# A change to a kernel

A Trainium2 kernel in raw Bass. Each change is traced through the code before it is run; then its result is given, and at the end why.

## The inputs

From the reference program:

~~~python
D_MODEL = 1024
BATCH = 1
SEQ = 256
DEPTH = 2
GRID_W = 64
CTX_LEN = 256
BLOCK = 128
WINDOW = 128
ROPE_THETA = 10000.0
A_HQ = 8
A_HKV = 2
A_HD = 64
B_H = 4
B_HD = 64
B_VD = 2 * B_HD
C_HQ = 8
C_HKV = 2
C_HD = 128
N_EXPERTS = 16
N_GROUPS = 4
EXPERTS_PER_GROUP = N_EXPERTS // N_GROUPS
TOP_K = 2
D_EXPERT = 512
N_EVEN = (DEPTH + 1) // 2
N_ODD = DEPTH // 2
ALPHA = (2 * DEPTH) ** 0.25
BETA = (8 * DEPTH) ** -0.25
LN_EPS = 1e-5
QK_EPS = 1e-6
SUBLN_EPS = 1e-5
EVEN_SPLITS = (A_HQ * A_HD, A_HKV * A_HD, A_HKV * A_HD, B_H * 2 * B_HD, B_H * 2 * B_HD, B_H * B_VD)
EVEN_IN = sum(EVEN_SPLITS)
EVEN_OUT = A_HQ * A_HD + B_H * B_VD
ODD_SPLITS = (C_HQ * C_HD, C_HKV * C_HD, C_HKV * C_HD)
ODD_IN = sum(ODD_SPLITS)
ODD_OUT = C_HQ * C_HD
DEPTH_2 = 4
N_MIXERS = 3
N_META = 16
NORM_EPS = 1e-6
FOX_HEADS = 16
FOX_HEAD_DIM = D_MODEL // FOX_HEADS
FOX_Q_BLOCK = 128
FOX_IN = 4 * D_MODEL + FOX_HEADS
GLA_HEADS = 4
GLA_DK = D_MODEL // 2 // GLA_HEADS
GLA_GATE_RANK = 16
def setup_inputs(seed=0):
    out = dict(first_inputs(seed))
    for name, value in second_inputs(seed + 1).items():
        if name != "x":
            out[name + "_2"] = value
    return out
def setup_inputs(seed=0):
    import zlib
    import numpy as np
    out = dict(_drawn_inputs(seed))
    spreads = {}
    factors = {'sink_logits': 8.0,
     'lam_k1': 8.0,
     'lam_q2': 5.041,
     'lam_k2': 6.836,
     'subln_g': 5.642,
     'q_norm_g': 8.0,
     'k_norm_g': 8.0,
     'fox_q_gain_2': 8.0,
     'fox_k_gain_2': 8.0,
     'gla_o_gain_2': 4.885,
     'gdn_o_gain_2': 7.314}
    for name, (base, spread) in spreads.items():
        noise = np.random.default_rng([zlib.crc32(name.encode()), seed]).standard_normal(out[name].shape)
        drawn = base * np.exp(spread * noise) if base else spread * noise
        out[name] = jnp.asarray(drawn.astype(out[name].dtype))
    for name, factor in factors.items():
        out[name] = (out[name] * factor).astype(out[name].dtype)
    return out
~~~

## The kernel

This version passes the check below. Parts that the changes do not touch are left out, as marked.

~~~python
from contextlib import ExitStack
import numpy as np
import concourse.bass as bass
from concourse import mybir
F32 = mybir.dt.float32
F32R = mybir.dt.float32r
U32 = mybir.dt.uint32
ACT = mybir.ActivationFunctionType
ALU = mybir.AluOpType
AX_X = mybir.AxisListType.X
P = 128
D = 1024
# ... lines 13 to 35 left out
LEVELS = 7
SMALL_COLS = [
    ("cond", KC * 2), ("b_mod", 96), ("ident", 128), ("ln_g", 32), ("ln_b", 32), ("norm_mix", 32), ("norm_ffn", 32),
# ... lines 39 to 44 left out
    ("levels", LEVELS * 128), ("group_rank", 4), ("expert_rank", 16), ("slots", P), ("entry", 16), ("eps", 6),
# ... lines 46 to 78 left out
def shape_constants():
    c = {}
    i = np.arange(P)
    c["ident"] = np.eye(P, dtype=np.float32)
# ... lines 83 to 95 left out
    c["levels"] = lv.reshape(P, LEVELS * P)
# ... lines 97 to 105 left out
    def mark(self, *name):
        self.n += 1
        self.numbers[name] = self.n
        return 1
    def at(self, *name):
        return self.numbers.get(name, 1)
class Core:
    def __init__(self, nc, ctx, dram, values):
# ... lines 114 to 117 left out
        self.X = self.sbuf("X", [P, KC, T1])
        with ExitStack() as scope:
            self.H = scope.enter_context(nc.sbuf_tensor("H", [P, KC, T1], F32))
# ... lines 121 to 133 left out
            self.room = scope.enter_context(nc.sbuf_tensor("room", [P, self.room_size], F32))
# ... lines 135 to 140 left out
        with ExitStack() as scope:
            def split(name, shape):
                return [scope.enter_context(nc.sbuf_tensor(f"{name}_{part}", shape, F32R)) for part in ("hi", "lo")]
# ... lines 144 to 146 left out
            self.AT = [scope.enter_context(nc.sbuf_tensor(f"act_T_{part}", [P, 2, P], F32R)) for part in ("hi", "lo")]
# ... lines 148 to 198 left out
        at, n = SMALL_AT[name]
        return self.small[0:rows, at:at + n]
    def carve(self, sizes, reserve=0):
        at, out = 0, {}
# ... lines 203 to 219 left out
        at = view.offset - self.room[:].offset
        n = view.shape[2]
        return [self.room_part[:, at + k * n + T.start:at + k * n + T.stop] for k in range(KC)]
    def mod(self, layer, part, k, stream):
        c = layer * 48 + part * 8 + k
# ... lines 225 to 252 left out
    def mark(self, *name):
        return self.count.mark(self.stage, *name)
    def at(self, *name):
        return self.count.at(self.stage, *name)
# ... lines 257 to 262 left out
        self.tensor_done, self.scalar_done, self.vector_done = (x.count.sem for x in (self.pe, self.act, self.dve))
# ... lines 264 to 278 left out
class ModSlots:
    PER_LAYER = 6 * D // WIDE
    SIDE = 4
    def __init__(self, core, first, n, at=None, banks=(4, 5, 7), turned=6):
# ... lines 283 to 334 left out
    def begin(self, dve):
# ... lines 336 to 338 left out
        dve.tensor_reduce(self.pick, c.s("ident").rearrange("p (g s) -> p s g", g=self.SIDE)[:, 0:2, :], AX_X, ALU.add)\
# ... lines 340 to 359 left out
class Modulation(Stage):
# ... lines 361 to 363 left out
    def sync(self, sp):
# ... lines 365 to 367 left out
        sp.dma_start(c.X[:], c.dram["xT"]).then_inc(c.x_in, 16)
# ... lines 369 to 381 left out
class Project(Stage):
# ... lines 383 to 442 left out
    def vector(self, dve):
        c, T = self.c, slice(self.t0, self.t1)
        def lower(s):
            hi, lo = self.slot_parts(s)
            for half in range(2):
                W = slice(half * SLOT // 2, (half + 1) * SLOT // 2)
                dve.wait_ge(c.hi_done, self.L0 + 2 * s + half + 1)
                dve.tensor_tensor(lo[:, W], c.ring[:, (self.g0 + s) % SLOTS, W], hi[:, W].bitcast(F32), ALU.subtract)\
# ... lines 451 to 454 left out
        for k in range(KC):
            dve.wait_ge(self.scalar_done, self.act.at("src", k))
            hi, lo = (p[k][:, T] for p in self.parts)
            dve.tensor_tensor(lo, self.src[:, k, T], hi.bitcast(F32), ALU.subtract)\
# ... lines 459 to 470 left out
def twice(dst):
    return lambda act, ps: act.activation(dst, ps.rearrange("p (g d) -> p g d", g=2).unsqueeze(2).to_broadcast(list(dst.shape)),
# ... lines 473 to 485 left out
class OddHeads(Stage):
# ... lines 487 to 493 left out
        at = min(range(len(EPS)), key=lambda j: abs(EPS[j] / QK_EPS - 1.0))
        self.eps = core.s("eps")[:, at:at + 1]
    def tensor(self, pe):
# ... lines 497 to 508 left out
        for i, x in enumerate(self.rotated):
# ... lines 510 to 515 left out
            if i == 1:
                pe.wait_ge(self.vector_done, self.dve.at("root"))
                pe.wait_ge(self.scalar_done, self.act.at("rs"))
                for h in range(len(self.K)):
                    for q in range(self.SIDE):
                        one = c.s("ident")[:, 32 * q + h:32 * q + h + 1].to_broadcast([P, P])
# ... lines 522 to 569 left out
class HeadRoots(Stage):
# ... lines 571 to 573 left out
        self.heads, self.gain, self.sq, self.root, self.column, self.after, self.mods = heads, gain, sq, root, column, after, mods
        at = min(range(len(EPS)), key=lambda j: abs(EPS[j] * after * after / eps - 1.0))
        self.eps = core.s("eps")[:, at:at + 1]
    def tensor(self, pe):
# ... lines 578 to 588 left out
        for h in range(self.HEADS):
            for q in range(self.SIDE):
                one = c.s("ident")[:, 32 * q + h:32 * q + h + 1].to_broadcast([P, P])
# ... lines 592 to 617 left out
class Attention(Stage):
    def __init__(self, core, items, p, s, pT, cols, mods=None, single=0):
# ... lines 620 to 686 left out
    def tensor(self, pe):
        c, N = self.c, len(self.items)
        ident = c.s("ident")
        for step in range(self.steps_through(3)):
# ... lines 691 to 714 left out
            for i in self.due(step, 2):
                it = self.items[i]
                for m, u in enumerate(self.buffers[i]):
# ... lines 718 to 720 left out
                    for b, (lo, n) in enumerate(self.blocks(it)):
                        tr = pe.transpose(c.ps[0:n, 4 + u, b * P:b * P + it["rows"]],
                                          self.p[0:it["rows"], self.home(i, m), lo:lo + n], ident[0:it["rows"], 0:it["rows"]])
# ... lines 724 to 746 left out
    SECOND_ON_VECTOR = False
    def by_vector(self, i, u):
        return self.SECOND_ON_VECTOR and self.pair(i) and u == 1
# ... lines 750 to 822 left out
    def scalar(self, act):
# ... lines 824 to 851 left out
                    act.wait_ge(self.tensor_done, self.pe.at("turned", i, u))
                    if self.user(i, u) is not None:
                        act.wait_ge(self.tensor_done, self.pe.at("out", self.user(i, u)))
                    act.activation(self.pT[:, u, 0:w], c.ps[:, 4 + u, 0:w], ACT.Copy).then_inc(self.scalar_done, self.act.mark("turned", i, u))
            for i in self.due(step, 3):
                it = self.items[i]
                act.wait_ge(self.tensor_done, self.pe.at("out", i))
                if "quad" in it:
                    for j, x in enumerate(it["out"]):
                        r = 64 * (j % 2)
                        ins = act.activation(x, self.out_ps(i)[r:r + 64, 32 * j:32 * j + META], ACT.Copy)
                else:
                    ins = act.activation(it["out"], self.out_ps(i)[:, 0:it["out"].shape[1]], ACT.Copy)
                ins.then_inc(self.scalar_done, self.act.mark("out", i))
            if self.follow:
                self.ahead_scalar(act, step)
        if self.follow:
# ... lines 869 to 874 stand in the diff
    def masks(self, dve):
        c = self.c
        dve.memset(self.wide, 0.0).then_inc(self.vector_done, self.dve.mark("zeros"))
        dve.tensor_scalar(self.sinks, c.s("sink"), -1.0, None, ALU.mult).then_inc(self.vector_done, self.dve.mark("sinks"))
        dve.wait_ge(self.vector_done, self.dve.at("zeros"))
        window = c.s("window").rearrange("p (q k) -> p q k", q=2)
        for q, at in enumerate((384, 256)):
            ins = dve.tensor_copy(self.wide[:, q, at:at + P], window[:, q, :])
        ins.then_inc(self.vector_done, self.dve.mark("masks"))
        dve.wait_ge(self.vector_done, self.dve.at("masks"))
    def pool(self, pool):
        pool.wait_ge(self.vector_done, self.dve.at("sinks"))
        for i in range(self.single):
            K = self.items[i]["keys"]
            for m in range(2):
                if self.earlier(i, m):
                    pool.wait_ge(self.scalar_done, self.act.at("exp", *self.earlier(i, m)))
                pool.tensor_copy(self.sb[:, self.home(i, m), K:K + 1], self.items[i]["sink"][m]).then_inc(self.sunk.sem, self.sunk.mark(i, m))
class CausalAttention(Attention):
    SECOND_ON_VECTOR = True
# ... lines 895 to 908 left out
class LayerNorm(Stage):
    MEAN, MEANS, SQUARES, ROOTS = 4, 5, 6, 7
    X_SCALAR = {True: (5, 6, 7), False: (0, 1, 2, 3, 4, 5)}
    def __init__(self, core, layer, which, streams, nxt, shift_to=None, mods=None):
# ... lines 913 to 917 left out
        self.layer, self.which, self.streams, self.nxt, self.shift_to = layer, which, streams, nxt, shift_to
# ... lines 919 to 928 left out
    def x_out(self, k):
        at = self.t0 if self.shift_to is None else self.shift_to
        return self.c.X[:, k, at:at + self.tn]
    def quarters(self):
        return [(q, self.t0 + q * self.w) for q in range(4)]
    def z(self, dve, k, y):
        c = self.c
        for st, s0 in self.streams:
            u = slice(s0, s0 + 256)
            ins = dve.scalar_tensor_tensor(c.ACC[:, k, u], y[:, s0 - self.t0:s0 - self.t0 + 256], self.gate(k, st), c.X[:, k, u],
# ... lines 939 to 950 left out
    def spread(self, pe, bank, rows):
        c = self.c
        for q, _ in self.quarters():
            mm = pe.matmul(c.ps[:, bank, q * self.w:(q + 1) * self.w], c.s("ident")[:, 32 * q:32 * q + 1].to_broadcast([P, P]), rows,
# ... lines 955 to 970 left out
    def tail_scalar(self, act):
# ... lines 972 to 998 left out
        if self.shift_to is not None:
            act.activation(c.X[:, :, 0:META], c.s("meta").rearrange("p (k t) -> p k t", k=KC), ACT.Copy)
    def columns_vector(self, dve):
        c = self.c
        if self.nxt:
            layer, part = self.nxt
            at, col = layer * 48 + part * 8, self.layer * 16 + self.which * 8
# ... lines 1006 to 1014 left out
    def tail_vector(self, dve):
# ... lines 1016 to 1018 left out
        for k in range(KC):
            dve.tensor_tensor(c.ACC[:, k, t], c.ACC[:, k, t], c.ps[:, self.MEANS, 0:self.tn], ALU.subtract)\
# ... lines 1021 to 1050 left out
class Router(Stage):
# ... lines 1052 to 1057 left out
    def ahead(self, dve):
        dve.tensor_reduce(self.m["side"], self.c.s("ident").rearrange("p (g h) -> p h g", g=4)[:, 0:16, :], AX_X, ALU.add)\
# ... lines 1060 to 1064 left out
    def tensor(self, pe):
        c, nt, ln = self.c, self.nt, self.behind
        at = SMALL_AT["w_router"][0]
# ... lines 1068 to 1073 left out
        def turn(b):
# ... lines 1075 to 1077 left out
            for k in range(4):
                tr = pe.transpose(c.ps[:, 5 + b % 3, k * P:(k + 1) * P],
                                  c.H[:, 4 * half + k, self.t0 + t * P:self.t0 + (t + 1) * P], c.s("ident"))
# ... lines 1081 to 1103 left out
        for t in range(nt):
            tr = pe.transpose(c.ps[0:16, 1, t * P:(t + 1) * P], self.m["g"][:, t, :], c.s("ident"))
# ... lines 1106 to 1126 left out
    def vector(self, dve):
# ... lines 1128 to 1135 left out
        bias = c.s("b_router").unsqueeze(1).to_broadcast([P, nt, 16])
# ... lines 1137 to 1149 left out
        mxb4 = mx.unsqueeze(2).to_broadcast([P, nt, 4])
        mxb16 = mx.unsqueeze(2).to_broadcast([P, nt, 16])
        step(dve.reduce_max(mx, gv, AX_X))
        step(dve.tensor_tensor(g2v, gv, mxb4, ALU.is_ge))
        step(dve.tensor_tensor(g2v, g2v, c.s("group_rank").unsqueeze(1).to_broadcast([P, nt, 4]), ALU.mult))
        step(dve.reduce_max(mx, g2v, AX_X))
        step(dve.tensor_tensor(g2v, g2v, mxb4, ALU.is_ge))
        member = g2.unsqueeze(2).to_broadcast([P, nt * 4, 4])
        step(dve.tensor_tensor(v, v, member, ALU.mult))
        step(dve.tensor_scalar(g3, g2, -1.0, BIG, ALU.add, ALU.mult))
        step(dve.tensor_tensor(v, v, g3.unsqueeze(2).to_broadcast([P, nt * 4, 4]), ALU.add))
        rank = c.s("expert_rank").unsqueeze(1).to_broadcast([P, nt, 16])
# ... lines 1162 to 1181 left out
        for j in range(2):
            for w in range(2):
                dve.tensor_tensor(words[:, :, j, w, :], picks[j], entry[:, :, j, w].unsqueeze(2).to_broadcast([P, nt, 16]), ALU.mult)
# ... lines 1185 to 1208 left out
class FeedForward(Stage):
    def __init__(self, core, t0, tn, groups, gate, up, down, gates=0):
# ... lines 1211 to 1245 left out
    def at(v, i, per_round):
        return v if i is None else v + i * per_round
# ... lines 1248 to 1274 left out
    def tensor(self, pe):
# ... lines 1276 to 1278 left out
        X = slice(0, tn)
# ... lines 1280 to 1283 left out
        def wide(kind, n, i=None):
            wh, wl = split_slot(kind, n, i, KC)
            for u in range(2):
# ... lines 1287 to 1293 left out
                for k in range(KC):
                    if n == 0 and kind == "G" and u == 0:
                        pe.wait_ge(self.vector_done, self.dve.at("H", k))
                    pe.matmul(out, wh[:, k, M], Hh[:, k, X], start=(k == 0), stop=False)
                    pe.matmul(out, wh[:, k, M], Hl[:, k, X], start=False, stop=False)
                    mm = pe.matmul(out, wl[:, k, M], Hh[:, k, X], start=False, stop=(k == KC - 1))
                mm.then_inc(c.mm_done, 1)
        def down(n, i=None):
            wh, wl = split_slot("D", n, i, 2)
            pe.wait_ge(c.gated_done, self.at(self.a0 + 2 * n + 2, i, 4))
            for j in range(KC):
# ... lines 1305 to 1307 left out
                for k in range(2):
                    ah, al = (a[:, 2 * (n % 2) + k, X] for a in (Ah, Al))
# ... lines 1310 to 1325 left out
    def scalar(self, act):
# ... lines 1327 to 1342 left out
        def gate_row(n, i=None):
# ... lines 1344 to 1348 left out
            row = c.dram["routes"][bass.ds(e, 1), 0:tn].to_broadcast([P, tn])
# ... lines 1350 to 1376 left out
    def vector(self, dve):
        c, tn = self.c, self.tn
        Ah, Al = c.AS
        def lower(kind, n, i=None, halves=(0, 1)):
            p = self.pos(kind, n)
            for half in halves:
# ... lines 1383 to 1385 left out
                dve.tensor_tensor(lo, c.ring[:, (self.g0 + p) % SLOTS, C], hi.bitcast(F32), ALU.subtract)\
                   .then_inc(c.lo_done, 1)
        def gated(n, i=None):
# ... lines 1389 to 1405 left out
            for u in range(2):
                dve.wait_ge(c.mul_done, product(self.ops - 1, u))
                hi = Ah[:, 2 * (n % 2) + u, 0:tn].bitcast(F32)
                dve.tensor_tensor(Al[:, 2 * (n % 2) + u, 0:tn], c.stat[:, u, 0:tn], hi, ALU.subtract)\
# ... lines 1410 to 1416 left out
        for k in range(KC):
            dve.wait_ge(self.scalar_done, self.act.at("H", k))
            dve.tensor_tensor(c.HS[1][:, k, 0:tn], c.H[:, k, self.t0:self.t0 + tn], c.HS[0][:, k, 0:tn].bitcast(F32),
                              ALU.subtract).then_inc(self.vector_done, self.dve.mark("H", k))
# ... lines 1421 to 1445 left out
class Experts(FeedForward):
# ... lines 1447 to 1539 left out
    def gathered_tensor(self, pe):
        c, N = self.c, self.N
        at = self.at
# ... lines 1543 to 1564 left out
        def rows(e, half, i=None):
# ... lines 1566 to 1569 left out
            for k in range(4):
                f = 4 * half + k
                tr = pe.transpose(c.ps[:, self.row_bank(e, half), k * P:(k + 1) * P], c.slot_tokens[:, e % 2, f * P:(f + 1) * P], c.s("ident"))
            tr.then_inc(self.rows_turned, 1)
        def turn(n, i=None):
# ... lines 1575 to 1577 left out
            for u in range(2):
                tr = pe.transpose(c.ps[:, 6, u * P:(u + 1) * P], c.stat[0:C, n % 2, u * P:(u + 1) * P], c.s("ident"))
# ... lines 1580 to 1622 left out
        for t in range(self.nt):
            pe.wait_ge(self.picks_added, t + 1)
            for half in range(2):
                for k in range(4):
                    f = 4 * half + k
                    tr = pe.transpose(c.ps[:, 2 * t + half, k * P:(k + 1) * P], c.token_out[:, 0, t, f * P:(f + 1) * P], c.s("ident"))
                tr.then_inc(self.out_turned, 1)
    def gathered_scalar(self, act):
        c, N, nt, at = self.c, self.N, self.nt, self.at
# ... lines 1632 to 1709 left out
    def gathered_vector(self, dve):
        c, N, nt, at = self.c, self.N, self.nt, self.at
        C = CAPACITY
        def lower(kind, n, i=None):
            p = self.pos(kind, n)
            for half in range(2):
# ... lines 1716 to 1718 left out
                dve.tensor_tensor(lo, c.ring[:, (self.g0 + p) % SLOTS, W], hi.bitcast(F32), ALU.subtract)\
                   .then_inc(c.lo_done, 1)
        def xlo(e, half, i=None):
            dve.wait_ge(self.xe_hi, at(2 * e + half + 1, i, 4))
            hi, lo = (x[:, e % 2, 4 * half:4 * half + 4, :] for x in self.Xe)
            dve.tensor_tensor(lo, c.ps[:, self.row_bank(e, half), :].rearrange("p (k s) -> p k s", k=4), hi.bitcast(F32), ALU.subtract)\
# ... lines 1725 to 1732 left out
        def alo(n, i=None):
            dve.wait_ge(self.ahi_done, at(n + 1, i, 4))
            dve.tensor_tensor(self.aT[1], c.ps[:, 6, 0:WIDE].rearrange("p (k s) -> p k s", k=2), self.aT[0].bitcast(F32), ALU.subtract)\
# ... lines 1736 to 1775 left out
class Normed(Stage):
# ... lines 1777 to 1780 left out
    def split_scalar(self, act):
        c = self.c
        for k in range(KC):
            if self.ready:
                self.ready(act, k)
            act.activation(self.parts[0][k], c.X[:, k, self.T], ACT.Copy, scale=self.gain[:, k:k + 1])\
               .then_inc(self.scalar_done, self.act.mark("hi", k))
            act.activation(self.sq[k], c.X[:, k, self.T], ACT.Square).then_inc(self.scalar_done, self.act.mark("sq", k))
    def split_vector(self, dve):
        for k in range(KC):
            hi, lo = (p[k] for p in self.parts)
            dve.wait_ge(self.scalar_done, self.act.at("hi", k))
            dve.scalar_tensor_tensor(lo, self.c.X[:, k, self.T], self.gain[:, k:k + 1], hi.bitcast(F32), ALU.mult, ALU.subtract)\
# ... lines 1794 to 1819 left out
class Stream:
# ... lines 1821 to 1840 left out
    def lower(self, dve, s, halves=(0, 1)):
        c = self.c
        hi, lo = self.slot_parts(s)
        for half in halves:
            W = slice(half * SLOT // 2, (half + 1) * SLOT // 2)
            dve.wait_ge(c.hi_done, self.L0 + 2 * s + half + 1)
            dve.tensor_tensor(lo[:, W], c.ring[:, (self.g0 + s) % SLOTS, W], hi[:, W].bitcast(F32), ALU.subtract)\
# ... lines 1848 to 1890 left out
class OutNorm(Stream, LayerNorm):
    def __init__(self, core, src, parts, sources, layer, streams, nxt, attention=None):
# ... lines 1893 to 1918 left out
    def split_lo(self, dve, k):
        t = slice(self.t0, self.t0 + self.tn)
        dve.wait_ge(self.scalar_done, self.act.at("hi", k))
        dve.tensor_tensor(self.parts[1][k][:, t], self.src[:, k, t], self.parts[0][k][:, t].bitcast(F32), ALU.subtract)\
# ... lines 1923 to 1943 left out
class NormProject(Stream, Normed):
    def __init__(self, core, gain, sources, items, sq, behind=None, zero=()):
# ... lines 1946 to 1955 left out
    def tensor(self, pe):
        c = self.c
        for i in range(len(self.items)):
# ... lines 1959 to 1963 left out
            if i == 3:
                pe.wait_ge(self.vector_done, self.dve.at("root"))
                for t, (t0, tn) in enumerate(TILES2):
                    mm = pe.matmul(c.ps[0:tn, 5, t:t + 1], self.rs[:, t0:t0 + tn], c.s("ident")[:, 0:1], start=True, stop=True)
# ... lines 1968 to 2012 left out
class FoxProject(NormProject):
# ... lines 2014 to 2022 left out
    def beside_tensor(self, pe, i):
        c, m = self.c, self.m
        n = self.turns.get(i + 2)
        if n is not None:
            pe.wait_ge(self.scalar_done, self.act.at("head square", n))
            if n >= 2:
                pe.wait_ge(self.scalar_done, self.act.at("head root", n - 2))
            pe.matmul(c.ps[:, 6 + n % 2, 0:self.heads[n][0].shape[1]], c.s("ones64"), self.squares[n % 4][:, 0:self.heads[n][0].shape[1]],
                      start=True, stop=True).then_inc(self.tensor_done, self.pe.mark("head sum", n))
        if i == 21:
            for k in range(KC):
                g = k % self.SIDE
                mm = pe.matmul(c.ps[32 * g:32 * g + 32, self.ROOT_BANK, 0:T2], self.wf[:, 16 * k:16 * k + 32], c.X[:, k, 0:T2],
# ... lines 2036 to 2053 left out
    def beside_scalar(self, act, i):
        c, m = self.c, self.m
        n = self.turns.get(i + 3)
        if n is not None:
            x = self.heads[n][0]
            act.wait_ge(*self.moved(n))
            if n >= 4:
                act.wait_ge(self.tensor_done, self.pe.at("head sum", n - 4))
            act.activation(self.squares[n % 4][:, 0:x.shape[1]], x, ACT.Square).then_inc(self.scalar_done, self.act.mark("head square", n))
        n = self.turns.get(i + 1)
        if n is not None:
            tn = self.heads[n][0].shape[1]
            act.wait_ge(self.tensor_done, self.pe.at("head sum", n))
            if n >= 4:
                act.wait_ge(self.vector_done, self.dve.at("head", n - 4))
            scale = self.heads[n][3]
            act.activation(self.roots[n % 4][:, 0:tn], c.ps[:, 6 + n % 2, 0:tn], ACT.Sqrt, bias=self.heads[n][4],
                           scale=1.0 / (64 * scale ** 2)).then_inc(self.scalar_done, self.act.mark("head root", n))
# ... lines 2072 to 2087 left out
    def beside_vector(self, dve, i):
        c, m = self.c, self.m
        if i == 2:
            dve.tensor_reduce(m["pick"], c.s("ident").rearrange("p (g h) -> p h g", g=self.SIDE)[:, 0:16, :], AX_X, ALU.add)\
               .then_inc(self.vector_done, self.dve.mark("pick"))
        n = self.turns.get(i)
        if n is not None:
# ... lines 2095 to 2097 left out
            dve.wait_ge(self.scalar_done, self.act.at("head root", n))
            dve.reciprocal(root, root).then_inc(self.vector_done, self.dve.mark("head root", n))
            dve.wait_ge(self.vector_done, self.dve.at("head root", n))
# ... lines 2101 to 2106 left out
            ins.then_inc(self.vector_done, self.dve.mark("head", n))
# ... lines 2108 to 2117 left out
        if i == 26:
            for t, (t0, tn) in enumerate(TILES2):
                dve.wait_ge(self.scalar_done, self.act.at("log", t))
                dve.scalar_tensor_tensor(m["lf"][0:tn, t, :], m["z"][0:tn, t, :], 0.0, m["w"][0:tn, t, :], ALU.min, ALU.subtract)\
                   .then_inc(self.vector_done, self.dve.mark("log", t))
class AddProject(Stream, Stage):
    def __init__(self, core, src, factor, sources, first, attention=None, spare=None):
# ... lines 2125 to 2138 left out
    def adder(self, k, T):
        return lambda dve, ps: dve.tensor_tensor(self.c.X[:, k, T], self.c.X[:, k, T], ps, ALU.add)
# ... lines 2141 to 2156 left out
    def split_lo(self, dve, k):
        dve.wait_ge(self.scalar_done, self.act.at("hi", k))
        dve.tensor_tensor(self.parts[1][k], self.src[k], self.parts[0][k].bitcast(F32), ALU.subtract)\
# ... lines 2160 to 2181 left out
class SwiGlu(Normed):
# ... lines 2183 to 2187 left out
        room = core.room_part
# ... lines 2189 to 2229 left out
    def at(v, i, per_round):
        return v if i is None else v + i * per_round
# ... lines 2232 to 2352 left out
    def lower(self, dve, kind, n, i=None, halves=(0, 1)):
        c, p = self.c, self.pos(kind, n)
        for half in halves:
# ... lines 2356 to 2358 left out
            dve.tensor_tensor(lo, c.ring[:, (self.g0 + p) % SLOTS, C], hi.bitcast(F32), ALU.subtract)\
# ... lines 2360 to 2362 left out
    def vector(self, dve):
# ... lines 2364 to 2371 left out
        def gated(n, i=None):
# ... lines 2373 to 2385 left out
            for u in range(2):
                done(2, u)
                dve.tensor_tensor(self.A[1][2 * (n % 2) + u], self.gates[u], self.A[0][2 * (n % 2) + u].bitcast(F32), ALU.subtract)\
                   .then_inc(c.gated_done, 1)
        def add(n, js, i=None):
            for j in js:
                dve.wait_ge(c.mm_done, self.at(self.result("D", n) + j + 1, i, 24))
                dve.wait_ge(c.add_done, self.at(self.d0 + 8 * (n - 1) + j + 1, i, 16))
                dve.tensor_tensor(c.X[:, j, T], c.X[:, j, T], c.ps[:, 4 + j % 4, 0:tn], ALU.add).then_inc(c.add_done, 1)
# ... lines 2395 to 2431 left out
class EvenProject(Stream, Stage):
# ... lines 2433 to 2452 left out
    def scalar(self, act):
# ... lines 2454 to 2456 left out
        for k in range(KC):
            for st, t0 in ((0, 0), (1, CTX)):
                ins = act.activation(self.parts[0][k][:, t0:t0 + 256], c.X[:, k, t0:t0 + 256], ACT.Identity,
# ... lines 2460 to 2465 left out
    def modulated(self, eng, k):
        c = self.c
        for st, t0 in ((0, 0), (1, CTX)):
            ins = eng.tensor_scalar(c.H[:, k, t0:t0 + 256], c.X[:, k, t0:t0 + 256], c.mod(0, 1, k, st), c.mod(0, 0, k, st),
                                    ALU.mult, ALU.add)
        return ins
    def vector(self, dve):
# ... lines 2473 to 2476 left out
        for k in range(KC):
# ... lines 2478 to 2483 left out
            dve.tensor_tensor(self.parts[1][k], c.H[:, k, :], self.parts[0][k].bitcast(F32), ALU.subtract)\
# ... lines 2485 to 2492 left out
        for layer, w in enumerate((fox[:, 0], gla, gdn, fox[:, 1])):
            gain = c.s("norm_mix")[:, layer * KC:(layer + 1) * KC].unsqueeze(2).to_broadcast([P, KC, 16])
# ... lines 2495 to 2502 left out
class EvenHeads(Stage):
# ... lines 2504 to 2533 left out
    def vector(self, dve):
# ... lines 2535 to 2554 left out
        dve.tensor_tensor(self.lam[:, 2:3], self.lam[:, 1:2], self.lam[:, 0:1], ALU.subtract)\
# ... lines 2556 to 2565 left out
class Store(Stage):
# ... lines 2567 to 2570 left out
    def sync(self, sp):
        c = self.c
        for k in range(KC):
            self.behind.added(sp, k)
            sp.dma_start(c.dram["outT"][k * P:(k + 1) * P, :], c.X[:, k, META:T2]).then_inc(c.stored, 16)
        sp.wait_ge(c.stored, 16 * KC)
class GlaProject(NormProject):
# ... lines 2578 to 2613 left out
    def beside_tensor(self, pe, i):
        c, m = self.c, self.m
        if i == 0:
            at = SMALL_AT["gla_wa"][0]
            for k in range(KC):
                g = k % 4
                mm = pe.matmul(c.ps[32 * g:32 * g + 32, self.LOW_RANK, 0:T2], c.small[:, at + 16 * k:at + 16 * k + 32],
                               c.X[:, k, 0:T2], start=(k < 4), stop=(k >= 4))
# ... lines 2622 to 2639 left out
        if i == 19:
            pe.wait_ge(self.vector_done, self.dve.at("kept", 4))
            pe.wait_ge(self.vector_done, self.dve.at("rest"))
            for t in range(2):
                t0, tn = TILES2[t]
                for h in range(4):
                    tr = pe.transpose(c.ps[0:tn, 4 + t, h * P:(h + 1) * P], m["KE"][:, h, t0:t0 + tn], c.s("ident"))
# ... lines 2647 to 2678 left out
        if i == 27:
            pe.wait_ge(self.vector_done, self.dve.at("head root"))
            for h in range(4):
                mm = pe.matmul(self.spread(h), c.s("ident")[:, 32 * h:32 * h + 1].to_broadcast([P, P]), m["hr"], start=True, stop=True)
# ... lines 2683 to 2685 left out
    def beside_scalar(self, act, i):
# ... lines 2687 to 2736 left out
        if i == 26:
            act.wait_ge(self.tensor_done, self.pe.at("squares"))
            act.activation(m["hr"], c.ps[:, self.SUMS, 0:T2], ACT.Sqrt, bias=c.s("eps")[:, 3:4], scale=1.0 / 256)\
               .then_inc(self.scalar_done, self.act.mark("head root"))
    def beside_vector(self, dve, i):
# ... lines 2742 to 2745 left out
        if i == 2:
# ... lines 2747 to 2751 left out
            levels = c.s("levels").rearrange("p (l t) -> p l t", l=LEVELS)
            for g in range(4):
                R = slice(32 * g, 32 * g + 32)
                dve.tensor_copy(m["masks"][R, 0, :], c.s("ident")[R, R])
                ins = dve.tensor_copy(m["masks"][R, 1:6, :], levels[R, 0:5, R])
# ... lines 2757 to 2760 left out
        if i == 7:
            dve.wait_ge(self.scalar_done, self.act.at("ln"))
            dve.scalar_tensor_tensor(m["g"], m["b"], 0.0, m["e"], ALU.min, ALU.subtract).then_inc(self.vector_done, self.dve.mark("g"))
# ... lines 2764 to 2769 left out
        if l is not None and l >= 0:
# ... lines 2771 to 2773 left out
            if l <= 3:
                ins = dve.tensor_tensor(e, b, b[:, :, half - 1:half].to_broadcast(list(e.shape)), ALU.subtract)
            else:
                ins = dve.tensor_tensor(e, b, b[:, :, :, half - 1:half].to_broadcast(list(e.shape)), ALU.subtract)
# ... lines 2778 to 2788 left out
        if l is not None and l <= 4:
# ... lines 2790 to 2797 left out
            ins = dve.copy_predicated(m["D"], mask.unsqueeze(1).to_broadcast([P, 8, 32]), bank[:, 0:256].rearrange("p (u t) -> p u t", u=8))
            if l <= 3:
                ins = dve.copy_predicated(m["A0"][0:META], mask[0:META, 0:META].unsqueeze(1).to_broadcast([META, 4, META]),
                                          bank[0:META, 256:256 + 4 * META].rearrange("p (h t) -> p h t", h=4))
            ins.then_inc(self.vector_done, self.dve.mark("kept", l))
        if i == 17:
            for t in range(2):
                t0, tn = TILES2[t]
                b = m["b"][:, :, t0:t0 + tn]
                ins = dve.tensor_tensor(m["KE"][:, :, t0:t0 + tn], b[:, :, tn - 1:tn].to_broadcast([P, 4, tn]), b, ALU.subtract)
# ... lines 2808 to 2816 left out
            dve.tensor_copy(m["S"][0].rearrange("p (a n) -> p a n", a=2), c.ps[:, 6:8, :]).then_inc(self.vector_done, self.dve.mark("state", 0))
# ... lines 2818 to 2821 left out
                ins = dve.scalar_tensor_tensor(m["S"][1][:, H], m["S"][0][:, H], m["ebl"][:, h:h + 1],
                                               c.ps[:, 4 + h // 2, 256 * (h % 2):256 * (h % 2) + 256], ALU.mult, ALU.add)
            ins.then_inc(self.vector_done, self.dve.mark("state", 1))
        for u in self.GATED.get(i, ()):
            if i == 27 and u == 6:
                dve.wait_ge(self.scalar_done, self.act.at("head root"))
                dve.reciprocal(m["hr"], m["hr"]).then_inc(self.vector_done, self.dve.mark("head root"))
# ... lines 2829 to 2832 left out
class GdnProject(NormProject):
# ... lines 2834 to 2853 left out
    def spread_in(self, act, dst, row, n, sem):
        rows = self.spread[row:row + n, :].rearrange("h t -> (h t)").unsqueeze(0).to_broadcast([P, n * T2])
        act.dma_start(dst, rows).then_inc(sem, 16)
    def tap(self, j, u):
        at = (u + 8) % 16 if u < 16 else u
# ... lines 2859 to 2861 left out
    def beside_tensor(self, pe, i):
        c, m = self.c, self.m
        if i == 4:
            at = SMALL_AT["gdn_wab"][0]
            for k in range(KC):
                g = k % self.SIDE
                mm = pe.matmul(c.ps[32 * g:32 * g + 32, self.LOGITS, 0:T2], c.small[:, at + 16 * k:at + 16 * k + 32],
                               c.X[:, k, 0:T2], start=(k < self.SIDE), stop=(k >= KC - self.SIDE))
# ... lines 2870 to 2878 left out
        if i == 13:
            pe.wait_ge(self.vector_done, self.dve.at("g", 2))
            for t, (t0, tn) in enumerate(TILES2):
# ... lines 2882 to 2884 left out
                mm = pe.matmul(c.ps[0:8, self.TURNED, 96 + t0:96 + t0 + tn], m["beta"][0:tn, t, :], c.s("ident")[0:tn, 0:tn],
# ... lines 2886 to 2942 left out
        for j, at in enumerate((12, 20)):
# ... lines 2944 to 2968 left out
    def beside_vector(self, dve, i):
        c, m = self.c, self.m
        if i == 2:
            dve.tensor_reduce(m["pick"], c.s("ident").rearrange("p (g h) -> p h g", g=self.SIDE)[:, 0:16, :], AX_X, ALU.add)\
# ... lines 2973 to 3005 left out
        for j, at in enumerate((13, 21)):
# ... lines 3007 to 3027 left out
class GdnChunk(Stage):
    GROUPS = (range(0, 4), range(4, 8))
    def __init__(self, core, m, t):
# ... lines 3031 to 3033 left out
        self.levels = (self.tn - 1).bit_length()
# ... lines 3035 to 3037 left out
    def psg(self, bank, g, n=None, rows=None):
        return self.c.ps[0:rows or self.tn, bank + g, :].rearrange("p (h t) -> p h t", h=4)[:, :, 0:n or self.tn]
    def head(self, bank, h, n=None):
        return self.c.ps[0:self.tn, bank + h // 4, (h % 4) * P:(h % 4) * P + (n or self.tn)]
    def tensor(self, pe):
        c, m, t0, n = self.c, self.m, self.t0, self.tn
        T, T3 = slice(t0, t0 + n), slice(3 + t0, 3 + t0 + n)
        for h in range(8):
            pe.matmul(self.head(0, h), m["K"][:, h, T3], m["KB"][:, h, T], start=True, stop=True)
            mm = pe.matmul(self.head(2, h), m["K"][:, h, T3], m["Q"][:, h, T3], start=True, stop=True)
        mm.then_inc(self.tensor_done, self.pe.mark("kk"))
        for h in range(8):
            pe.transpose(self.head(4, h, P), m["K"][:, h, T3], c.s("ident"))
            mm = pe.transpose(self.head(6, h, P), m["V"][:, h, T3], c.s("ident"))
        mm.then_inc(self.tensor_done, self.pe.mark("turned"))
        pe.wait_ge(self.vector_done, self.dve.at("part", 0))
        for g, heads in enumerate(self.GROUPS):
            for h in heads:
                mm = pe.matmul(self.head(0, h), m["BT"][0:n, 0, h, 0:n], c.s("ident")[0:n, 0:n], start=True, stop=True)
            mm.then_inc(self.tensor_done, self.pe.mark("BX", 0, g))
        pe.wait_ge(self.scalar_done, self.act.at("vb"))
        if self.t > 0:
            for h in range(8):
                mm = pe.matmul(self.head(6, h, P), m["KBE"][:, h, T], m["S"][:, h, :], start=True, stop=True)
            mm.then_inc(self.tensor_done, self.pe.mark("kS"))
        for l in range(1, self.levels):
            pe.wait_ge(self.vector_done, self.dve.at("part", l))
            for g, heads in enumerate(self.GROUPS):
                pe.wait_ge(self.vector_done, self.dve.at("X", l - 1, g))
                for h in heads:
                    mm = pe.matmul(self.head(0, h), m["BT"][0:n, l % 2, h, 0:n], m["Xm"][0:n, h, 0:n], start=True, stop=True)
                mm.then_inc(self.tensor_done, self.pe.mark("BX", l, g))
# ... lines 3070 to 3076 stand in the diff
            pe.wait_ge(self.vector_done, self.dve.at("X", self.levels - 1, g))
            for h in heads:
                mm = pe.matmul(self.head(2, h, P), m["XT"][0:n, h, 0:n], m["VB"][0:n, h, :], start=True, stop=True)
            mm.then_inc(self.tensor_done, self.pe.mark("vnew", g))
        for g, heads in enumerate(self.GROUPS):
            pe.wait_ge(self.scalar_done, self.act.at("vnew", g))
            for h in heads:
                if self.t > 0:
                    pe.matmul(self.out(h), m["S"][:, h, :], m["QE"][:, h, T], start=True, stop=False)
                mm = pe.matmul(self.out(h), m["VN"][0:n, h, :], m["AT"][0:n, h, 0:n], start=(self.t == 0), stop=True)
            mm.then_inc(self.tensor_done, self.pe.mark("o", g))
            if self.t < 2:
                for h in heads:
                    mm = pe.matmul(c.ps[:, h // 4, (h % 4) * P:(h % 4 + 1) * P], m["KD"][0:n, h, :], m["VN"][0:n, h, :],
                                   start=True, stop=True)
                mm.then_inc(self.tensor_done, self.pe.mark("kv", g))
        if self.last:
# ... lines 3094 to 3101 left out
            for h in range(8):
                row = 32 * (h % 4) + h // 4
                pe.matmul(self.spread(h), c.s("ident")[:, row:row + 1].to_broadcast([P, P]), m["root"], start=True, stop=True)
# ... lines 3105 to 3108 left out
    def vector(self, dve):
        c, m, t0, n = self.c, self.m, self.t0, self.tn
        T = slice(t0, t0 + n)
        dve.tensor_tensor(m["bl"][0:n, :], m["BB"][0:n, :, t0 + n - 1], m["b"][0:n, self.t, :], ALU.subtract).then_inc(self.vector_done, self.dve.mark("bl"))
        for h in range(8):
            dve.tensor_scalar(m["U"][0:n, h, 0:n], m["BB"][0:n, h, T], m["b"][0:n, self.t, h:h + 1], 0.0,
                                         ALU.subtract, ALU.min).then_inc(self.vector_done, self.dve.mark("diff", h))
        dve.wait_ge(self.scalar_done, self.act.at("decay"))
        dve.wait_ge(self.tensor_done, self.pe.at("kk"))
        LT, AT, U = m["LT"][0:n, :, 0:n], m["AT"][0:n, :, 0:n], m["U"][0:n, :, 0:n]
        X, XT, BT = m["Xm"][0:n, :, 0:n], m["XT"][0:n, :, 0:n], m["BT"][0:n, :, :, 0:n]
        levels = c.s("levels").rearrange("p (l t) -> p l t", l=LEVELS)
        ident = c.s("ident")[0:n, 0:n].unsqueeze(1)
        def part(l):
            mask = levels[0:n, l, 0:n].unsqueeze(1).to_broadcast([n, 8, n])
            dve.tensor_tensor(BT[:, l % 2], LT, mask, ALU.mult).then_inc(self.vector_done, self.dve.mark("part", l))
        dve.tensor_tensor(LT, self.psv(0), U, ALU.mult).then_inc(self.vector_done, self.dve.mark("LT"))
        dve.wait_ge(self.vector_done, self.dve.at("LT"))
        part(0)
        dve.tensor_tensor(AT, self.psv(2), U, ALU.mult).then_inc(self.vector_done, self.dve.mark("AT0"))
        dve.wait_ge(self.vector_done, self.dve.at("part", 0))
        dve.tensor_tensor(XT, ident.to_broadcast([n, 8, n]), BT[:, 0], ALU.subtract)
        for g in range(2):
            H = slice(4 * g, 4 * g + 4)
            dve.wait_ge(self.tensor_done, self.pe.at("BX", 0, g))
            dve.tensor_tensor(X[:, H], ident.to_broadcast([n, 4, n]), self.psg(0, g), ALU.subtract)\
               .then_inc(self.vector_done, self.dve.mark("X", 0, g))
        part(1)
        if self.t > 0:
            dve.wait_ge(self.tensor_done, self.pe.at("kS"))
            dve.tensor_tensor(m["VB"][0:n, :, :], m["VB"][0:n, :, :], self.psv(6, P), ALU.subtract).then_inc(self.vector_done, self.dve.mark("r"))
        dve.wait_ge(self.vector_done, self.dve.at("AT0"))
        dve.tensor_tensor(AT, AT, c.s("upto")[0:n, 0:n].unsqueeze(1).to_broadcast([n, 8, n]), ALU.mult)
        if self.last:
            dve.memset(m["column"], 0.0).then_inc(self.vector_done, self.dve.mark("zeros"))
# ... lines 3144 to 3149 stand in the diff
                H = slice(2 * (l - 2), min(2 * (l - 1), 8))
                if l <= 5:
                    o = m["OT"][:, H, 0:t0]
                    dve.scalar_tensor_tensor(o, o, c.s("gdn_og"), m["G"][:, H, 0:t0], ALU.mult, ALU.mult)
            if self.t == 0:
                if l == 1:
                    dve.wait_ge(self.scalar_done, self.act.at("eb"))
                later = slice(n, T2)
                for h in range(8 * (l - 1) // (self.levels - 1), 8 * l // (self.levels - 1)):
                    dve.tensor_tensor(m["QE"][:, h, later], m["Q"][:, h, 3 + n:3 + T2], m["EB"][:, h, later], ALU.mult)
                    dve.tensor_tensor(m["KBE"][:, h, later], m["KB"][:, h, later], m["EB"][:, h, later], ALU.mult)
            for g in range(2):
# ... lines 3162 to 3171 stand in the diff
                dve.wait_ge(self.scalar_done, self.act.at("square", g))
                dve.scalar_tensor_tensor(m["OT"][:, H, t0:t0 + n], self.psg(6, g, n, P), c.s("gdn_og"), m["G"][:, H, t0:t0 + n],
                                         ALU.mult, ALU.mult)
            if self.t == 0:
                dve.wait_ge(self.tensor_done, self.pe.at("kv", g))
                dve.tensor_copy(m["S"][:, 4 * g:4 * g + 4, :], self.psg(0, g, P, P))
            if self.t == 1:
                dve.wait_ge(self.tensor_done, self.pe.at("kv", g))
                for h in heads:
                    dve.scalar_tensor_tensor(m["S"][:, h, :], m["S"][:, h, :], m["EB"][:, h, t0 + n - 1:t0 + n],
                                             self.psg(0, g, P, P)[:, h % 4, :], ALU.mult, ALU.add)
        if self.last:
            dve.wait_ge(self.scalar_done, self.act.at("root"))
            dve.reciprocal(m["root"], m["root"]).then_inc(self.vector_done, self.dve.mark("root"))
    def scalar(self, act):
        c, m, t0, n = self.c, self.m, self.t0, self.tn
        U = m["U"][0:n, :, 0:n]
# ... lines 3189 to 3196 left out
        for h in range(8):
            ins = act.activation(m["VB"][0:n, h, :], self.head(6, h, P), ACT.Copy, scale=m["beta"][0:n, self.t, h:h + 1])
        for h in range(8):
            ins = act.activation(m["KD"][0:n, h, :], self.head(4, h, P), ACT.Copy, scale=m["bl"][0:n, h:h + 1])
# ... lines 3201 to 3203 left out
        for l in range(1, self.levels):
            for g in range(2):
# ... lines 3206 to 3211 left out
                act.activation(U[:, H], self.psg(0, g), ACT.Copy).then_inc(self.scalar_done, self.act.mark("BX", l, g))
        for g in range(2):
            H = slice(4 * g, 4 * g + 4)
            act.wait_ge(self.tensor_done, self.pe.at("vnew", g))
            act.activation(m["VN"][0:n, H, :], self.psg(2, g, P), ACT.Copy).then_inc(self.scalar_done, self.act.mark("vnew", g))
        for g in range(2):
            H = slice(4 * g, 4 * g + 4)
            act.wait_ge(self.tensor_done, self.pe.at("o", g))
            if self.last:
                act.activation(m["SQ"][:, H, t0:t0 + n], self.psg(6, g, n, P), ACT.Square).then_inc(self.scalar_done, self.act.mark("square", g))
            else:
                act.activation(m["OT"][:, H, t0:t0 + n], self.psg(6, g, n, P), ACT.Copy)
# ... lines 3224 to 3349 left out
def fox(c, j, layer, behind, first=0):
# ... lines 3351 to 3363 left out
    at = 16 * KC * j
# ... lines 3365 to 3374 left out
    for h in range(0, 16, 2):
        pair = slice((h // 2) * P, (h // 2 + 1) * P)
        for t, (t0, tn) in enumerate(TILES2):
# ... lines 3378 to 3380 left out
            items.append(dict(
                rows=P, keys=keys, heads=2,
                maps=[[(Q[R, h // 2, t0:t0 + P], KZ[h + o][R, 0:keys]),
                       (c.s("ident")[R, 64 * o + h + o:64 * o + h + o + 1].to_broadcast([64, P]), m["CT"][R, 0:keys])]
# ... lines 3385 to 3388 left out
        if h % 4 == 0 and first == 0:
            four = range(h, h + 4)
            items.append(dict(
                rows=P, keys=META, maps=[[]],
                quad=[[(Q[:, n // 2, 0:32], KZ[n][:, 0:META]), (c.s("ident")[:, n:n + 1].to_broadcast([P, 32]), m["CT"][:, 0:META])]
# ... lines 3394 to 3409 left out
    at = 2 * quarter
# ... lines 3411 to 3422 left out
def gdn(c, layer, behind):
# ... lines 3424 to 3429 left out
    m["Xm"], m["LT"], m["XT"] = (x[:, :, T2:T2 + P] for x in (c.X, c.H, c.ACC))
    m["VB"], m["KD"], m["U"], m["AT"] = (c.ext[:, j] for j in range(4))
    m["VN"], m["BT"] = m["VB"], c.ext[:, 4:6]
# ... lines 3433 to 3444 left out
    at = min(range(len(EPS)), key=lambda j: abs(EPS[j] / NORM_EPS - 1.0))
# ... lines 3446 to 3458 left out
def build(nc, dram, values, limit=None):
    with ExitStack() as ctx:
        core = Core(nc, ctx, dram, values)
# ... lines 3462 to 3467 left out
        def run(eng, part, early=None):
            for n, stage in enumerate(stages):
# ... lines 3470 to 3473 left out
                part(stage, eng)
# ... lines 3475 to 3556 left out
~~~

## The check

Each version is built for the chip and then run in the instruction-level simulator with its race detector on. The run must end, and the outputs must be finite and agree with the reference within bounds. A version can fail by a data race, a semaphore race, a deadlock, NaN or inf, wrong values, a read of memory that it has not written, or a refusal by the build. The simulator fills memory that was never written with NaN and refuses most reads of bytes that still belong to an earlier tile.

## Change 1, to the kernel above

~~~diff
--- before.py
+++ after.py
@@ -869,6 +869,7 @@
             for step in range(self.steps_through(3), N + 5 + self.lag()):
                 self.ahead_scalar(act, step)
 class WindowAttention(Attention):
+    SECOND_ON_VECTOR = True
     def __init__(self, core, items, p, s, pT, cols, mods, single, wide, sinks):
         super().__init__(core, items, p, s, pT, cols, mods, single)
         self.wide, self.sinks = wide, sinks
@@ -3070,7 +3071,8 @@
             for g, heads in enumerate(self.GROUPS):
                 pe.wait_ge(self.scalar_done, self.act.at("BX", l, g))
                 for h in heads:
-                    pe.matmul(self.head(2, h), m["XT"][0:n, h, 0:n], m["U"][0:n, h, 0:n], start=True, stop=True)
+                    if l + 1 < self.levels:
+                        pe.matmul(self.head(2, h), m["XT"][0:n, h, 0:n], m["U"][0:n, h, 0:n], start=True, stop=True)
                     mm = pe.matmul(self.head(4, h), m["U"][0:n, h, 0:n], m["XT"][0:n, h, 0:n], start=True, stop=True)
                 mm.then_inc(self.tensor_done, self.pe.mark("XBX", l, g))
         for g, heads in enumerate(self.GROUPS):
@@ -3144,6 +3146,8 @@
             dve.wait_ge(self.vector_done, self.dve.at("zeros"))
             dve.memset(m["column"][:, 31:32], 1.0).then_inc(self.vector_done, self.dve.mark("column"))
         for l in range(1, self.levels):
+            if l + 1 < self.levels:
+                part(l + 1)
             if self.last and l >= 2:
                 if l == 2:
                     dve.wait_ge(self.scalar_done, self.act.at("squares before"))
@@ -3162,10 +3166,9 @@
                 H = slice(4 * g, 4 * g + 4)
                 dve.wait_ge(self.tensor_done, self.pe.at("XBX", l, g))
                 dve.wait_ge(self.vector_done, self.dve.at("X", l - 1, g))
-                dve.tensor_tensor(X[:, H], X[:, H], self.psg(2, g), ALU.subtract)
+                if l + 1 < self.levels:
+                    dve.tensor_tensor(X[:, H], X[:, H], self.psg(2, g), ALU.subtract)
                 dve.tensor_tensor(XT[:, H], XT[:, H], self.psg(4, g), ALU.subtract).then_inc(self.vector_done, self.dve.mark("X", l, g))
-                if g == 0 and l + 1 < self.levels:
-                    part(l + 1)
         for g, heads in enumerate(self.GROUPS):
             if self.last:
                 H = slice(4 * g, 4 * g + 4)
~~~

### Trace

1. The hunks, in order.
- Hunk 1: `WindowAttention` sets `SECOND_ON_VECTOR = True`; touches `by_vector(i, u)`, `self.pT[:, u]`, PSUM bank `4 + u`, mark `("turned", i, u)`.
- Hunk 2: in `GdnChunk.tensor` the matmul into `self.head(2, h)` (banks 2, 3) is skipped at the last level.
- Hunk 3: `part(l + 1)` moves to the top of the vector level loop; it writes `BT[:, (l + 1) % 2]` and marks `("part", l + 1)`.
- Hunk 4: the `X[:, H]` subtract from `self.psg(2, g)` is skipped at the last level; the old `part(l + 1)` call after `g == 0` is removed.

2. Hunk 1. `by_vector` is now true for paired items at `u == 1`, so the copy of bank 5 into `pT[:, 1]` presumably moves to VectorE, which can read PSUM. `CausalAttention` already sets the flag, but the lines that use `by_vector`, and the vector method of `WindowAttention`, are left out; the printed lines do not decide this hunk.

3. Hunks 2 and 4, the last level. For `n = 128`, `levels = (127).bit_length() = 7`, so `l` runs 1 to 6; for `n = 16`, `levels = 4`, `l` runs 1 to 3. Is `X` read after the last level? After the loop the PE reads `m["XT"]` and `m["VB"]` for `vnew`; `m["Xm"]` is read only in the `BX` matmul, for `l` below `levels`, and in the in-place subtract itself. The skipped value is dead. The marks `("XBX", l, g)` and `("X", l, g)` sit on the instructions that remain.

4. Banks 2 and 3 at `vnew`. The last reader of bank `2 + g` is now the subtract at level 5. `pe.wait_ge(self.vector_done, self.dve.at("X", self.levels - 1, g))` waits for count of `("X", 6, g)`, later than level 5's subtract on the vector counter, so `vnew` overwrites a bank already read.

5. Hunk 3, the two slots of `BT`. `part(l)` writes slot `l % 2`. The PE's `BX` at level `l` reads `m["BT"][0:n, l % 2, h, 0:n]` for both groups. So `part(l + 1)` overwrites the slot that `BX` of level `l - 1` read. Is every such read complete before the moved write?

6. Trip `l = 1`: `part(2)` writes slot 0. Its readers are the `BX 0` matmuls, closed by `dve.wait_ge(self.tensor_done, self.pe.at("BX", 0, g))` for both `g`, and the vector subtract `XT = ident - BT[:, 0]`, earlier on the same engine. That is a write after a read on VectorE, with the two `X` subtracts, `part(1)` and the `AT` multiply between; the Trainium skill, "PSUM — Partial Sum Buffer", states that the VectorE queue is strict FIFO. Is there also a semaphore edge? The subtract carries no mark. `dve.wait_ge(self.vector_done, self.dve.at("AT0"))` covers only instructions up to `AT0`, issued before it. In the old order `part(2)` came after `dve.wait_ge(self.vector_done, self.dve.at("X", 0, 0))` and `("XBX", 1, 0)`, and mark `("X", 0, 0)` follows the `XT` subtract, so an edge existed.

7. Following that edge in the new order. Before the new `part(2)`, the vector waits since the `XT` subtract are `("BX", 0, g)`, `"kS"` when `t > 0`, `"AT0"`, and `"zeros"` when `self.last`. `BX 0` waits only on `("part", 0)`, before the subtract. `kS` waits on scalar `"vb"`, issued before any `BX` copy, and nothing printed ties it to a vector mark after the subtract. `"zeros"` is a later vector mark, so the last chunk keeps an edge. For `t = 0` and `t = 1` no wait shows the read of `BT[:, 0]` complete before `part(2)` writes it.

8. Does that count as unordered? The Trainium skill, "VectorE: DVE Perf Modes", measures same-engine read-after-write as unsafe without a semaphore; on write-after-read it does not say. The code shows both kinds left bare: `XT` is written by the unmarked subtract, and `X` and `XT` are rewritten in place. At level `l`, though, those rewrites follow `("X", l - 1, g)`, and `AT` follows `"AT0"`; the waits guard reads of fresh data. With in-order execution a later write cannot land before an instruction several places earlier has read, so the values are safe; what remains is how the detector treats a bare same-engine overwrite.

9. Trips `l = 2` to 5. `part(3)` writes slot 1, read by `BX 1` of both groups. Iteration 1 already waited `("XBX", 1, 1)`, marked after all `BX 1` matmuls, which complete in program order. At `l = 5`, `part(6)` writes slot 0 after `("XBX", 4, 1)`. Closed. `l = 6` writes nothing.

10. Readers and hangs. `pe.wait_ge(self.vector_done, self.dve.at("part", l))` precedes each `BX l`. `part` has no wait of its own, so moving it earlier adds no cycle; marks are renumbered by name. `LT` was waited at `"LT"`.

11. Weighing. Hunks 2 and 4 remove dead work. The cross-engine overwrites of `BT` close on `("BX", 0, g)` and `("XBX", l - 1, 1)`. The riskiest new access is `part(2)` overwriting `BT[:, 0]` behind the `XT` subtract with only queue order, four instructions apart; a detector that wants a semaphore there would report a data race. Hunk 1 is undecided by the printed lines. The forecast is a pass, with a race as the main alternative.

Verdict before the run: it passes the check (chance of passing: 57 in 100).

### Result

The version failed with a data race.

~~~text
RaceCondition: Single-core race (core 0)
WRITE(room) without proper synchronization with prior op READ(room) which is DVE instruction #2518, but this WRITE is only synchronized with DVE instructions through #2517.
Prior Instruction I-29139 : DVE TensorTensor wait:S[GdnChunk_vector]>=11 out=[dt.float32@ACC_set+272:[[4096, 16], [512, 8], [1, 16]]] in=[dt.float32@small_set+112:[[5200, 16], [0, 8], [1, 16]], dt.float32@room_set+20096:[[22144, 16], [128, 8], [1, 16]]] op=AluOpType.subtract 
Current Instruction I-29147 : DVE TensorTensor out=[dt.float32@room_set+20096:[[22144, 16], [128, 8], [1, 16]]] in=[dt.float32@H_set+272:[[4096, 16], [512, 8], [1, 16]], dt.float32@small_set+4390:[[5200, 16], [0, 8], [1, 16]]] op=AluOpType.mult  update:S[GdnChunk_vector]++1
~~~

## Trying a fix

Step 7 found it: #2518, waiting for 11 (`("part", 0)`), is the `XT` subtract reading `BT[:, 0]`; I-29147 is `part(2)`; #2517 is `AT0`. The repair needs a vector wait past #2518; `("X", 0, 0)` follows it and restores the old edge.

~~~diff
--- before.py
+++ after.py
@@ -3148,4 +3148,5 @@
         for l in range(1, self.levels):
             if l + 1 < self.levels:
+                dve.wait_ge(self.vector_done, self.dve.at("X", l - 1, 0))
                 part(l + 1)
             if self.last and l >= 2:
~~~

The wait counts a vector mark placed after the `XT` subtract, so the read of slot 0 is complete before `part(2)` writes it, for every chunk. At later levels it names a mark already issued, so it adds no deadlock and renumbers nothing. PE reads of `BT` stay closed by the `BX 0` and `XBX` waits. The remaining risk is the left-out code behind hunk 1, which likely ran before this chunk. Chance of passing: 90 in 100.

The patched version passed the check.

The run confirms that the added wait closes the reported race and that no later fault shows; the patched version was not run on a chip. It cures the fault. Only the wait at `l == 1` is needed for `BT[:, 0]`; from `l = 2` the slot's readers are on the PE and closed by `("XBX", l - 1, 1)`. `part(l + 1)` keeps its early place before the level's `XBX` wait. Hunk 1 was not tested alone.

## Why change 1 failed

The rule comes from the message: between two VectorE compute instructions, a write must be synchronized, by a wait or an explicit drain, behind an earlier read of the same bytes. In the original kernel the wait on `("X", l - 1, g)` stood before `part(2)` and protected the slot.

On a chip (not run) harm is unlikely but not settled: the Trainium skill, "PSUM — Partial Sum Buffer", calls the VectorE queue strict FIFO, and several instructions lie between, but what "VectorE: DVE Perf Modes" measures is read-after-write.

The trace in hindsight. Steps 6 and 7 found the exact pair: "no wait shows the read of `BT[:, 0]` complete before `part(2)` writes it". Step 8 then discounted it with "The code shows both kinds left bare", a false claim. Its examples are not bare, as the step itself goes on to note: the in-place `XT[:, H]` and `X[:, H]` rewrites follow `("X", l - 1, g)`, a mark later than the unmarked subtract, and `AT` follows `"AT0"`. Step 8's "so the values are safe" rests on queue order alone and is not established. Step 6 had itself shown that the old position of `part(2)` carried an edge and step 7 that the new one lost it; that sufficed to forecast a race. Step 11 ranked queue order above the missing edge. Hunk 1, left undecided, stands unchanged in the patched version, which passed.

To carry over. When a write into a rotating slot is moved earlier on VectorE, list every earlier reader of that slot, same-engine ones included, and find the wait or explicit drain that covers each in the new position. If no wait, direct or through other engines, and no explicit drain covers one of them there, forecast a race in this checker, whatever the queue order.
